# Transformer layer: two feed-forward blocks around three gated attention branches

A Trainium2 kernel in Tile, and a series of changes to it. Each change is traced through the code, then its result is given.

The kernel runs a feed-forward block, a layer norm, three gated attention branches (latent, dilated and memory), an output projection with a second norm, and a second feed-forward block with a third norm. Each operand of `mm3` is split from fp32 into a float32r high part and a remainder, and `mm3` adds three products in a PSUM bank taken from eight. `wload` brings weights in on the SP queue, and ScalarE and VectorE make the two parts. `manual_schedule` keeps PE and SP in the order of the code, while dependency tracking on tiles and slots orders the other engines. In each `LN`, `half` adds the residual and gathers statistics for 512 columns, and `vec` normalises the row.

## The inputs

The reference program's inputs, by name, type and shape:

~~~text
x: float32 [1, 512, 1024]
mem: float32 [1, 256, 1024]
w_in: float32 [1, 1024, 8736]
mla_q_norm: float32 [1, 256]
mla_kv_norm: float32 [1, 256]
w_uq: float32 [1, 256, 768]
w_ukv: float32 [1, 256, 1024]
w_mem_kv: float32 [1, 1024, 1024]
w_br_mla: float32 [1, 512, 1024]
w_br_dil: float32 [1, 512, 1024]
w_br_mem: float32 [1, 512, 1024]
w_o: float32 [1, 1024, 1024]
ffn1_w_gate: float32 [1, 1024, 2816]
ffn1_w_up: float32 [1, 1024, 2816]
ffn1_w_down: float32 [1, 2816, 1024]
ffn2_w_gate: float32 [1, 1024, 2816]
ffn2_w_up: float32 [1, 1024, 2816]
ffn2_w_down: float32 [1, 2816, 1024]
ln1_g: float32 [1, 1024]
ln1_b: float32 [1, 1024]
ln2_g: float32 [1, 1024]
ln2_b: float32 [1, 1024]
ln3_g: float32 [1, 1024]
ln3_b: float32 [1, 1024]
~~~

## The kernel

This version passes the check below.

~~~python
import math
from contextlib import ExitStack
import numpy as np
import concourse.bass as bass
import concourse.tile as tile
from concourse import mybir
F32 = mybir.dt.float32
F32R = mybir.dt.float32r
AF = mybir.ActivationFunctionType
OP = mybir.AluOpType
AX = mybir.AxisListType
PSUM = bass.MemoryType.PSUM
P = 128
D = 1024
S = 512
KT = D // P
TT = S // P
FF = 2816
NF = FF // P
ALPHA = 2.0 ** 0.25
EPS = 1e-5
NEG = -1.0e30
AHEAD = 200
C_Q, C_KV, C_KR, C_DIL, C_MQ, C_G = 0, 256, 512, 544, 5152, 5664
DSC = 128.0 ** -0.5
ASC = 96.0 ** -0.5
def build(tc, a, out):
    nc = tc.nc
    es = ExitStack()
    def pool(name, bufs=1, stack=es, **kw):
        if kw.get("space") is None:
            kw["reuse_waits"] = "tile"
        return stack.enter_context(tc.tile_pool(name=name, bufs=bufs, **kw))
    const = pool("const")
    wp = pool("wp")
    up = pool("up")
    sm = pool("sm")
    psp = pool("psp", space=PSUM)
    dram = pool("dram", space=bass.MemoryType.DRAM)
    ident = const.tile([P, P], F32, name="ident")
    mhalf = const.tile([P, 4], F32, name="mhalf")
    nc.vector.memset(mhalf, -0.5)
    h1_d = dram.tile([S, D], F32, name="h1_d")
    h2_d = dram.tile([S, D], F32, name="h2_d")
    mk_d = dram.tile([P, D], F32, name="mk_d")
    mv_d = dram.tile([P, D], F32, name="mv_d")
    def bank(name):
        return psp.tile([P, S], F32, name=name, tag="bank", bufs=8)
    def load(dst, src):
        nc.sync.dma_start(dst, src)
    def wload(src, n=D, hp=None, lp=None, eng=None, parts=1):
        with tc.high_priority(offset=AHEAD):
            raw = wp.tile([P, D], F32, name="raw", tag="raw", bufs=3)
            hi = wp.tile([P, D], F32R, name="whi", tag="whi", bufs=4) if hp is None else hp
            lo = wp.tile([P, D], F32R, name="wlo", tag="wlo", bufs=4) if lp is None else lp
            for i in range(parts):
                c = slice(i * n // parts, (i + 1) * n // parts)
                nc.sync.dma_start(raw[:, c], src[:, c])
            for i in range(parts):
                c = slice(i * n // parts, (i + 1) * n // parts)
                nc.scalar.activation(hi[:, c], raw[:, c], AF.Copy)
                (eng or nc.vector).tensor_tensor(out=lo[:, c], in0=raw[:, c], in1=hi[:, c].bitcast(F32), op=OP.subtract)
        return hi[:, :n], lo[:, :n]
    def split(hi, lo, src):
        nc.scalar.activation(hi, src, AF.Copy)
        nc.vector.tensor_tensor(out=lo, in0=src, in1=hi.bitcast(F32), op=OP.subtract)
    def mm3(ps, l, r, first, last, **kw):
        lh, ll = l
        rh, rl = r
        nc.tensor.matmul(ps, lh, rh, start=first, stop=False, **kw)
        nc.tensor.matmul(ps, lh, rl, start=False, stop=False, **kw)
        nc.tensor.matmul(ps, ll, rh, start=False, stop=last, **kw)
    def pick(t, *ix):
        return tuple(x[ix] for x in t)
    A = slice(None)
    def rstd_of(var, n, scale, eps, name):
        ve = sm.tile([P, n], F32, name=name + "_ve", tag=f"ve{n}", bufs=4)
        nc.vector.tensor_scalar(ve, var, scale, eps, op0=OP.mult, op1=OP.add)
        rs = sm.tile([P, n], F32, name=name + "_rs", tag=f"rs{n}", bufs=4)
        nc.gpsimd.tensor_tensor(out=rs, in0=ve, in1=mhalf[:, :n], op=OP.pow)
        return rs
    class LN:
        def __init__(self, name, stack, g, b, res, dst=None, spill=None, final=None):
            self.name, self.res, self.dst, self.spill, self.final = name, res, dst, spill, final
            self.pl = pool("ln_" + name, stack=stack)
            self.g = self.pl.tile([P, D], F32, name=name + "g")
            self.b = self.pl.tile([P, D], F32, name=name + "b")
            load(self.g, g.rearrange("(o d) -> o d", o=1).broadcast_to([P, D]))
            load(self.b, b.rearrange("(o d) -> o d", o=1).broadcast_to([P, D]))
            self.r, self.st, self.x = {}, {}, {}
        def pre(self, hf, toks):
            for t in toks:
                n = f"{self.name}{t}"
                x = self.pl.tile([P, S], F32, name=f"{n}x{hf}", tag="x", bufs=4)
                load(x, self.res[t * P:(t + 1) * P, hf * S:(hf + 1) * S])
                self.x[t, hf] = x
        def half(self, t, hf, ps):
            n = f"{self.name}{t}"
            if t not in self.r:
                self.r[t] = self.pl.tile([P, D], F32, name=n + "r", tag="r", bufs=4)
                self.st[t] = sm.tile([P, 2, 6], F32, name=n + "st", tag="st", bufs=6)
            r = self.r[t]
            c = slice(hf * S, (hf + 1) * S)
            nc.vector.scalar_tensor_tensor(out=r[:, c], in0=self.x[t, hf], scalar=2.0 * ALPHA, in1=ps, op0=OP.mult, op1=OP.add)
            nc.vector.bn_stats(self.st[t][:, hf], r[:, c])
        def vec(self, t, fast=False):
            n = f"{self.name}{t}"
            r = self.r[t]
            mv = sm.tile([P, 2], F32, name=n + "mv", tag="mv", bufs=4)
            nc.vector.bn_aggr(mv, self.st[t])
            rs = rstd_of(mv[:, 1:2], 1, 1.0, 4.0 * EPS, n)
            nm = sm.tile([P, 1], F32, name=n + "nm", tag="nm", bufs=4)
            nc.vector.scalar_tensor_tensor(out=nm, in0=mv[:, 0:1], scalar=-1.0, in1=rs, op0=OP.mult, op1=OP.mult)
            for hf in range(2):
                c = slice(hf * S, (hf + 1) * S)
                if fast and hf == 0:
                    nc.vector.scalar_tensor_tensor(out=r[:, c], in0=r[:, c], scalar=mv[:, 0:1], in1=self.g[:, c], op0=OP.subtract, op1=OP.mult)
                    nc.vector.scalar_tensor_tensor(out=r[:, c], in0=r[:, c], scalar=rs, in1=self.b[:, c], op0=OP.mult, op1=OP.add)
                else:
                    nc.scalar.activation(r[:, c], r[:, c], AF.Identity, bias=nm, scale=rs)
                    (nc.vector if fast else nc.gpsimd).tensor_tensor(out=r[:, c], in0=r[:, c], in1=self.g[:, c], op=OP.mult)
                    nc.vector.tensor_tensor(out=r[:, c], in0=r[:, c], in1=self.b[:, c], op=OP.add)
                if self.final is not None:
                    nc.sync.dma_start(self.final[t * P:(t + 1) * P, c], r[:, c])
        def spill_out(self, t):
            nc.sync.dma_start(self.spill[t * P:(t + 1) * P], self.r[t])
        def tr(self, t):
            r = self.r[t]
            for hf in range(2):
                tp = bank(f"{self.name}{t}tp")
                for j in range(4):
                    nc.tensor.transpose(tp[:, j * P:(j + 1) * P], r[:, hf * S + j * P:hf * S + (j + 1) * P], ident)
                o = pick(self.dst, A, slice(hf * 4, hf * 4 + 4), slice(t * P, (t + 1) * P))
                split(o[0], o[1], tp.rearrange("p (a b) -> p a b", b=P))
    def xpair(name):
        return (up.tile([P, KT, S], F32R, name=name + "h", tag="xh"), up.tile([P, KT, S], F32R, name=name + "l", tag="xl"))
    class FFN:
        def __init__(self, n, stack, xT, wgu, wd):
            self.n, self.xT, self.wgu, self.wd = n, xT, wgu, wd
            self.pl = pool("ffn" + n, stack=stack, side="right")
            self.h = {}
        def weight(self, f, j, parts=1):
            return [x.rearrange("p (k c) -> p k c", c=P) for x in wload(self.wgu[f, j], parts=parts)]
        def weights(self, f):
            return [self.weight(f, j) for j in range(2)]
        def mms(self, w, ps, c):
            for j in range(2):
                for k in range(KT):
                    mm3(ps[j][:, c], pick(w[j], A, k), pick(self.xT, A, k, c), k == 0, k == KT - 1)
        def act(self, f, ps):
            sg = self.pl.tile([P, S], F32, name=f"sg{f}", tag="sg", bufs=2)
            hv = self.pl.tile([P, S], F32, name=f"hv{f}", tag="hv", bufs=2)
            nc.scalar.activation(sg, ps[0], AF.Silu)
            nc.vector.tensor_tensor(out=hv, in0=ps[1], in1=sg, op=OP.mult)
            h = (self.pl.tile([P, S], F32R, name=f"hh{f}"), self.pl.tile([P, S], F32R, name=f"hl{f}"))
            split(h[0], h[1], hv)
            self.h[f] = h
        def tiles(self, f0, f1):
            for f in range(f0, f1):
                ps = [bank(f"gu{f}"), bank(f"gv{f}")]
                self.mms(self.weights(f), ps, A)
                self.act(f, ps)
        def down(self, hf, toks, done, order=range(NF // 2), have={}):
            ps = {t: bank(f"dn{t}") for t in toks}
            kept = {}
            for n, c in enumerate(order):
                kept[c] = w = have[c] if c in have else [x.rearrange("p (k c) -> p k c", c=S) for x in wload(self.wd[hf, c])]
                for j in range(2):
                    f = 2 * c + j
                    for t in toks:
                        mm3(ps[t], pick(self.h[f], A, slice(t * P, (t + 1) * P)), pick(w, A, j),
                            n == 0 and j == 0, n == NF // 2 - 1 and j == 1)
            for t in toks:
                done(t, hf, ps[t])
            return kept
    pe_order = ExitStack()
    pe_order.enter_context(tc.manual_schedule(engines={mybir.EngineType.PE, mybir.EngineType.SP}))
    xT = xpair("x")
    s_x = ExitStack()
    xp = pool("xraw", stack=s_x)
    def conv(hi, lo, raw):
        nc.scalar.activation(hi, raw, AF.Copy)
        nc.vector.tensor_tensor(out=lo, in0=raw, in1=hi.bitcast(F32), op=OP.subtract)
    xr = xp.tile([P, KT, S], F32, name="xr")
    wr = [xp.tile([P, D], F32, name=f"wr{j}") for j in range(2)]
    w0 = [[wp.tile([P, D], F32R, name="whi", tag="whi", bufs=4), wp.tile([P, D], F32R, name="wlo", tag="wlo", bufs=4)] for j in range(2)]
    s_ln = ExitStack()
    s_f = ExitStack()
    f1 = FFN("1", s_f, xT, a["wgu1"], a["wd1"])
    def xk(k0, k1):
        c0, c1 = k0 % 2 * S, (k1 - 1) % 2 * S + S
        nc.sync.dma_start(xr[:, k0:k1].rearrange("p k s -> p (k s)"), a["xT"][k0 // 2][:, c0:c1])
        conv(xT[0][:, k0:k1], xT[1][:, k0:k1], xr[:, k0:k1])
    def wk(j, c):
        nc.sync.dma_start(wr[j][:, c], a["wgu1"][0, j][:, c])
        conv(w0[j][0][:, c], w0[j][1][:, c], wr[j][:, c])
    xk(0, 1)
    wk(0, slice(0, 512))
    wk(1, slice(0, 512))
    xk(1, 2)
    xk(2, 4)
    wk(0, slice(512, 1024))
    wk(1, slice(512, 1024))
    xk(4, 6)
    xk(6, 8)
    load(ident, a["ident"])
    s_x.close()
    ps = [bank("gu0"), bank("gv0")]
    for k in range(KT):
        for j in range(2):
            mm3(ps[j], [x.rearrange("p (k c) -> p k c", c=P)[:, k] for x in w0[j]], pick(xT, A, k), k == 0, k == KT - 1)
    f1.act(0, ps)
    f1.tiles(1, NF)
    mT = xpair("mem")
    mT = [x.rearrange("p k s -> p (k s)")[:, :KT * 256].rearrange("p (k s) -> p k s", s=256) for x in mT]
    uT = xpair("u")
    ln1 = LN("a", s_ln, a["ln1_g"], a["ln1_b"], a["x"], dst=uT, spill=h1_d)
    ln1.pre(0, range(TT))
    f1.down(0, range(TT), ln1.half)
    ln1.pre(1, range(TT))
    for c in range(2):
        wload(a["memT"][c], hp=mT[0][:, 4 * c:4 * c + 4].rearrange("p k s -> p (k s)"),
              lp=mT[1][:, 4 * c:4 * c + 4].rearrange("p k s -> p (k s)"))
    held = []
    f1.down(1, range(TT), lambda *z: held.append(z))
    s_f.close()
    for t in range(TT):
        ln1.half(*held[t])
        if t > 0:
            ln1.vec(t - 1)
    ln1.vec(TT - 1)
    s_m = ExitStack()
    mp = pool("memkv", stack=s_m)
    mk = mp.tile([P, 4, 256], F32, name="mk")
    mv = mp.tile([P, 2, S], F32, name="mvv")
    for h in range(4):
        w = [x.rearrange("p (k c) -> p k c", c=P) for x in wload(a["wmk"][h])]
        ps = bank("mkps")
        for k in range(KT):
            mm3(ps[:, :256], pick(w, A, k), pick(mT, A, k), k == 0, k == KT - 1)
        nc.scalar.activation(mk[:, h], ps[:, :256], AF.Copy)
    vps = [bank("mvps") for _ in range(2)]
    for c in range(4):
        if c == 2:
            ln1.tr(0)
        w = [x.rearrange("p (k c) -> p k c", c=S) for x in wload(a["wmv"][c])]
        for j in range(2):
            k = 2 * c + j
            for b in range(2):
                mm3(vps[b], pick(mT, A, k, slice(b * P, (b + 1) * P)), pick(w, A, j), k == 0, k == KT - 1)
    for b in range(2):
        nc.scalar.activation(mv[:, b], vps[b], AF.Copy)
    s_acc = ExitStack()
    accp = pool("acc", stack=s_acc, side="right")
    acc = [accp.tile([P, S], F32, name=f"acc{f}") for f in range(KT)]
    def proj(src, name):
        w = [x.rearrange("p (k c) -> p k c", c=P) for x in wload(src)]
        ps = bank(name)
        for k in range(KT):
            mm3(ps, pick(w, A, k), pick(uT, A, k), k == 0, k == KT - 1)
        return ps
    def gate(b, f, dst):
        ps = proj(a["wg"][b, f], f"g{b}{f}")
        nc.scalar.activation(dst, ps, AF.Tanh, scale=0.5)
    class Gates:
        def __init__(self, b, tiles):
            self.todo = [(b, f, d) for f, d in tiles]
            self.k = 0
        def fill(self, n):
            while n > 0 and self.todo:
                b, f, d = self.todo[0]
                if self.k == 0:
                    self.w = [x.rearrange("p (k c) -> p k c", c=P) for x in wload(a["wg"][b, f])]
                    self.ps = bank(f"g{b}{f}")
                mm3(self.ps, pick(self.w, A, self.k), pick(uT, A, self.k), self.k == 0, self.k == KT - 1)
                self.k += 1
                n -= 1
                if self.k == KT:
                    self.k = 0
                    self.todo.pop(0)
                    nc.scalar.activation(d, self.ps, AF.Tanh, scale=0.5)
    wbr = {}
    def branch_y(b, f, oT):
        if f % 2 == 0:
            wbr[b] = [x.rearrange("p (f k c) -> p f k c", k=4, c=P) for x in wload(a["wbr"][b, f // 2])]
        ps = bank(f"y{b}{f}")
        for k in range(4):
            mm3(ps, pick(wbr[b], A, f % 2, k), pick(oT, A, k), k == 0, k == 3)
        return ps
    s_oa = ExitStack()
    oap = pool("oa", stack=s_oa, side="right")
    oA = (oap.tile([P, 4, S], F32R, name="oAh"), oap.tile([P, 4, S], F32R, name="oAl"))
    s_a = ExitStack()
    ap_ = pool("mlac", stack=s_a, side="right")
    cosT = ap_.tile([P, S], F32, name="cosT")
    sinT = ap_.tile([P, S], F32, name="sinT")
    gc = ap_.tile([P, S], F32, name="gc", tag="tmp", bufs=3)
    cT = (ap_.tile([P, 4, S], F32R, name="cTh"), ap_.tile([P, 4, S], F32R, name="cTl"))
    load(gc[:, :256], a["mla_q_norm"].rearrange("(o d) -> o d", o=1).broadcast_to([P, 256]))
    load(gc[:, 256:], a["mla_kv_norm"].rearrange("(o d) -> o d", o=1).broadcast_to([P, 256]))
    load(cosT, a["cosT"])
    load(sinT, a["sinT"])
    wc = [[x.rearrange("p (k c) -> p k c", c=S) for x in wload(a["wc"][c])] for c in range(4)]
    cns = {}
    def c_proj(t):
        ps = bank(f"c{t}")
        for k in range(KT):
            mm3(ps, pick(uT, A, k, slice(t * P, (t + 1) * P)), pick(wc[k // 2], A, k % 2), k == 0, k == KT - 1)
        cn = ap_.tile([P, S], F32, name=f"cn{t}", tag="tmp", bufs=3)
        ss = sm.tile([P, 2], F32, name=f"ss{t}", tag="ss", bufs=4)
        for j in range(2):
            nc.scalar.activation(cn[:, j * 256:(j + 1) * 256], ps[:, j * 256:(j + 1) * 256], AF.Square, accum_out=ss[:, j:j + 1])
        rs = rstd_of(ss, 2, 1.0 / 256, EPS, f"rc{t}")
        for j in range(2):
            q = slice(j * 256, (j + 1) * 256)
            nc.vector.scalar_tensor_tensor(out=cn[:, q], in0=ps[:, q], scalar=rs[:, j:j + 1], in1=gc[:, q], op0=OP.mult, op1=OP.mult)
        cns[t] = cn
    def c_tr(t):
        tp = bank(f"ct{t}")
        for j in range(4):
            nc.tensor.transpose(tp[:, j * P:(j + 1) * P], cns[t][:, j * P:(j + 1) * P], ident)
        o = pick(cT, A, A, slice(t * P, (t + 1) * P))
        split(o[0], o[1], tp.rearrange("p (a b) -> p a b", b=P))
    def k_rope():
        w = [x.rearrange("p (k c) -> p k c", c=64) for x in wload(a["wkr"], n=512)]
        ps = bank("kr")
        for k in range(KT):
            mm3(ps[:64], pick(w, A, k), pick(uT, A, k), k == 0, k == KT - 1)
        kr = aq.tile([32, 2, S], F32R, name="kr")
        r1 = ap_.tile([P, S], F32, name="kr1", tag="tmp", bufs=3)
        r2 = ap_.tile([P, S], F32, name="kr2", tag="tmp", bufs=3)
        nc.vector.tensor_tensor(out=r1[:32], in0=ps[:32], in1=cosT[:32], op=OP.mult)
        nc.vector.tensor_tensor(out=r2[:32], in0=ps[32:64], in1=sinT[32:64], op=OP.mult)
        nc.vector.tensor_tensor(out=r1[:32], in0=r1[:32], in1=r2[:32], op=OP.add)
        split(kr[:, 0], kr[:, 1], r1[:32])
        return kr
    def v_proj():
        w = [x.rearrange("p (k c) -> p k c", c=S) for x in wload(a["wmla"][3])]
        for t in range(TT):
            ps = bank(f"va{t}")
            for k in range(2):
                mm3(ps, pick(cT, A, 2 + k, slice(t * P, (t + 1) * P)), pick(w, A, k), k == 0, k == 1)
            split(vA[0][:, t], vA[1][:, t], ps)
    qk = {}
    rope = {}
    def mla_qk(pr, wts):
        wq, wk = wts
        tiles = {}
        for h in (2 * pr, 2 * pr + 1):
            q = aq.tile([96, 2, S], F32R, name=f"q{h}", tag="q", bufs=3)
            k = aq.tile([96, 2, S], F32R, name=f"k{h}", tag="k", bufs=3)
            tiles[h] = (q, k)
            nc.gpsimd.dma_start(k[64:96], kr)
            i = h % 4
            nc.gpsimd.dma_start(q[64:96], rope[h // 4][32 * i:32 * i + 32])
        for w, ci, which in ((wq, 0, 0), (wk, 2, 1)):
            ps = bank(f"qk{pr}")
            for k in range(2):
                mm3(ps, pick(w, A, k), pick(cT, A, ci + k), k == 0, k == 1)
            for j in range(2):
                tl = tiles[2 * pr + j][which]
                split(tl[:64, 0], tl[:64, 1], ps[64 * j:64 * j + 64])
        qk.update(tiles)
    def mla_rope(g, wr, ws):
        p1, p2 = bank(f"rp{g}"), bank(f"rs{g}")
        for w, ps in ((wr, p1), (ws, p2)):
            for k in range(2):
                mm3(ps, pick(w, A, k), pick(cT, A, k), k == 0, k == 1)
        r1 = ap_.tile([P, S], F32, name=f"r1{g}", tag="tmp", bufs=3)
        r2 = ap_.tile([P, S], F32, name=f"r2{g}", tag="tmp", bufs=3)
        nc.vector.tensor_tensor(out=r1, in0=p1, in1=cosT, op=OP.mult)
        nc.vector.tensor_tensor(out=r2, in0=p2, in1=sinT, op=OP.mult)
        nc.vector.tensor_tensor(out=r1, in0=r1, in1=r2, op=OP.add)
        r = aq.tile([P, 2, S], F32R, name=f"rope{g}", tag="rope", bufs=1)
        split(r[:, 0], r[:, 1], r1)
        rope[g] = r
    def mla_chunk(c):
        h, l = [x.rearrange("p (g k c) -> p g k c", g=4, c=P) for x in wload(a["wmla"][c])]
        return [(h[:, g], l[:, g]) for g in range(4)]
    def softmax_rows(ps, pt, n, scale, tag):
        mx = sm.tile([P, 1], F32, name=tag + "mx", tag="mx", bufs=8)
        nb = sm.tile([P, 1], F32, name=tag + "nb", tag="nb", bufs=8)
        dn = sm.tile([P, 1], F32, name=tag + "dn", tag="dn", bufs=8)
        nc.vector.reduce_max(mx, ps, axis=AX.X)
        nc.vector.tensor_scalar(nb, mx, -scale, None, op0=OP.mult)
        nc.scalar.activation(pt, ps, AF.Exp, bias=nb, scale=scale, accum_out=dn)
        rc = sm.tile([P, 1], F32, name=tag + "rc", tag="rc", bufs=8)
        nc.vector.reciprocal(rc, dn)
        nc.vector.tensor_scalar(pt, pt, rc, None, op0=OP.mult)
    pA, tA = {}, {}
    def mla_scores(h):
        q, k = qk[h]
        pA[h] = []
        for t in range(TT):
            ps = bank(f"s{h}{t}")
            c = slice(t * P, (t + 1) * P)
            mm3(ps, (q[:, 0, c], q[:, 1, c]), (k[:, 0], k[:, 1]), True, True)
            pt = aq.tile([P, S], F32, name=f"p{h}{t}", tag="pm", bufs=4)
            softmax_rows(ps, pt, S, ASC, f"m{h}{t}")
            pA[h].append(pt)
    def mla_tr(h):
        tA[h] = []
        for b in range(4):
            tp = bank(f"pt{h}{b}")
            for t in range(TT):
                nc.tensor.transpose(tp[:, t * P:(t + 1) * P], pA[h][t][:, b * P:(b + 1) * P], ident)
            hi = aq.tile([P, S], F32R, name=f"pth{h}{b}", tag="pt", bufs=7)
            lo = aq.tile([P, S], F32R, name=f"ptl{h}{b}", tag="pt", bufs=7)
            split(hi, lo, tp)
            tA[h].append((hi, lo))
    def mla_pv(h):
        po = bank(f"o{h}")
        for b in range(4):
            mm3(po[:64], pick(vA, A, b, slice(h * 64, h * 64 + 64)), tA[h][b], b == 0, b == 3)
        r = slice(64 * (h % 2), 64 * (h % 2) + 64)
        split(oA[0][r, h // 2], oA[1][r, h // 2], po[:64])
    ln1.tr(1)
    c_proj(0)
    ln1.tr(2)
    c_proj(1)
    c_tr(0)
    ln1.tr(3)
    c_proj(2)
    nc.sync.dma_start(mk_d, mk.rearrange("p h s -> p (h s)"))
    nc.sync.dma_start(mv_d, mv.rearrange("p h s -> p (h s)"))
    for t in range(TT):
        ln1.spill_out(t)
    s_m.close()
    c_tr(1)
    c_proj(3)
    c_tr(2)
    s_ln.close()
    aq = pool("mla", stack=s_a, side="right")
    vA = (aq.tile([P, 4, S], F32R, name="vAh"), aq.tile([P, 4, S], F32R, name="vAl"))
    kr = k_rope()
    c_tr(3)
    ga = Gates(0, enumerate(acc))
    ga.fill(8)
    c0 = mla_chunk(0)
    mla_rope(0, c0[2], c0[3])
    v_proj()
    mla_qk(0, (c0[0], c0[1]))
    ga.fill(8)
    mla_scores(0)
    for h in range(8):
        if h == 0:
            c1 = mla_chunk(1)
            mla_qk(1, (c1[0], c1[1]))
        if h == 1:
            c2 = mla_chunk(2)
            mla_rope(1, c2[0], c2[1])
        if h == 2:
            mla_qk(2, (c1[2], c1[3]))
        if h == 4:
            mla_qk(3, (c2[2], c2[3]))
        if h > 0:
            mla_pv(h - 1)
        ga.fill(6)
        mla_tr(h)
        if h + 1 < 8:
            mla_scores(h + 1)
    s_a.close()
    s_b = ExitStack()
    bp = pool("dil", stack=s_b)
    vB = {}
    ue = (bp.tile([P, KT, P], F32R, name="ueh"), bp.tile([P, KT, P], F32R, name="uel"))
    for j in range(2):
        nc.gpsimd.dma_start(ue[j][:, :, 64:], uT[j][:, :, :64])
        nc.gpsimd.dma_start(ue[j][:, :, :64], uT[j][:, :, S - 64:])
    def dil_v(hp):
        w1 = [[x.rearrange("p (k c) -> p k c", c=S) for x in wload(a["wv1"][hp, c])] for c in range(4)]
        v1 = (bp.tile([P, 4, S], F32R, name=f"v1h{hp}", tag="v1h"), bp.tile([P, 4, S], F32R, name=f"v1l{hp}", tag="v1l"))
        for r in range(4):
            ps = bank(f"v1{r}")
            for k in range(KT):
                l = [x[:, k].rearrange("p (j r) -> p r j", r=4)[:, r] for x in uT]
                mm3(ps, l, pick(w1[k // 2], A, k % 2), k == 0, k == KT - 1)
            split(v1[0][:, r], v1[1][:, r], ps)
            if hp == 0 and r == 0:
                mla_pv(7)
        w0 = [[x.rearrange("p (k c) -> p k c", c=256) for x in wload(a["wv0"][hp, c])] for c in range(2)]
        v0 = (bp.tile([P, 4, 256], F32R, name=f"v0h{hp}", tag="v0h"), bp.tile([P, 4, 256], F32R, name=f"v0l{hp}", tag="v0l"))
        for e2 in range(2):
            ps = bank(f"v0{e2}")
            for e in (2 * e2, 2 * e2 + 1):
                o = ps[:, (e % 2) * 256:(e % 2) * 256 + 256]
                for k in range(KT):
                    l = pick(uT, A, k, slice(64 + P * e, 64 + P * e + P)) if e < 3 else pick(ue, A, k)
                    mm3(o, l, pick(w0[k // 4], A, k % 4), k == 0, k == KT - 1)
            split(v0[0][:, 2 * e2:2 * e2 + 2].rearrange("p a b -> p (a b)"), v0[1][:, 2 * e2:2 * e2 + 2].rearrange("p a b -> p (a b)"), ps)
        vB[hp] = (v0, v1)
    qkB = {}
    def dil_proj(g, h, j):
        ps = proj(a["wdqk"][h, g, j], f"dp{g}{h}{j}")
        hi = bp.tile([P, S], F32R, name=f"dh{g}{h}{j}", tag="dqk", bufs=14)
        lo = bp.tile([P, S], F32R, name=f"dl{g}{h}{j}", tag="dqk", bufs=14)
        if g == 0:
            split(hi, lo, ps)
        else:
            split(hi.rearrange("p (r j) -> p r j", r=4), lo.rearrange("p (r j) -> p r j", r=4), ps.rearrange("p (j r) -> p r j", r=4))
        qkB[g, h, j] = (hi, lo)
    def span(side, t):
        return (64, 256) if side == 0 and t == 0 else (0, 192) if side == 0 and t == 3 else (0, 256)
    stB, pB, tB = {}, {}, {}
    def dil_scores(h):
        bias = bp.tile([P, 512], F32, name=f"bias{h}", tag="bias", bufs=1)
        nc.gpsimd.dma_start(bias, a["dbias"][h])
        st = sm.tile([P, 2, 4, 2, 2], F32, name=f"dst{h}", tag="dst", bufs=2)
        nm = sm.tile([P, 2, 4], F32, name=f"dnm{h}", tag="dnm", bufs=2)
        pts = [bp.tile([P, 4, 256], F32, name=f"dp{i}{h}", tag="dp", bufs=2) for i in range(2)]
        nc.gpsimd.memset(pts[0][:, 0, :64], 0.0)
        nc.gpsimd.memset(pts[0][:, 3, 192:], 0.0)
        for side in range(2):
            pt = pts[side]
            for t2 in range(2):
                ps = bank(f"ds{h}{side}{t2}")
                for t in (2 * t2, 2 * t2 + 1):
                    c = slice(t * P, (t + 1) * P)
                    o = (t % 2) * 256
                    lo, hi = span(side, t)
                    if side == 0:
                        k0 = t * P - 64
                        mm3(ps[:, o + lo:o + hi], pick(qkB[0, h, 0], A, c), pick(qkB[0, h, 1], A, slice(k0 + lo, k0 + hi)), True, True)
                    else:
                        for g in (1, 2):
                            oo = o + (g - 1) * P
                            mm3(ps[:, oo:oo + P], pick(qkB[g, h, 0], A, c), pick(qkB[g, h, 1], A, c), True, True)
                for t in (2 * t2, 2 * t2 + 1):
                    o = (t % 2) * 256
                    lo, hi = span(side, t)
                    nc.vector.tensor_tensor_reduce(out=pt[:, t, lo:hi], in0=ps[:, o + lo:o + hi], in1=bias[:, side * 256 + lo:side * 256 + hi],
                                                   op0=OP.add, op1=OP.max, scale=1.0, scalar=NEG, accum_out=st[:, side, t, 0, 0:1])
                    nc.vector.tensor_scalar(nm[:, side, t:t + 1], st[:, side, t, 0, 0:1], -DSC, None, op0=OP.mult)
                    nc.scalar.activation(pt[:, t, lo:hi], pt[:, t, lo:hi], AF.Exp, bias=nm[:, side, t:t + 1], scale=DSC,
                                         accum_out=st[:, side, t, 0, 1:2])
        d0 = dram.tile([S, 2], F32, name=f"x0{h}")
        d1 = dram.tile([S, 2], F32, name=f"x1{h}")
        nc.gpsimd.dma_start(d0.rearrange("(t p) c -> p t c", p=P), st[:, 0, :, 0])
        nc.gpsimd.dma_start(d1.rearrange("(j r) c -> j r c", r=4), st[:, 1, :, 0])
        nc.gpsimd.dma_start(st[:, 1, :, 1], d0.rearrange("(j r) c -> j r c", r=4))
        nc.gpsimd.dma_start(st[:, 0, :, 1], d1.rearrange("(t p) c -> p t c", p=P))
        stB[h], pB[h] = st, pts
    def dil_mix(h):
        v = stB[h].rearrange("p s t o c -> p (s t) o c")
        mm = sm.tile([P, 8], F32, name=f"mm{h}", tag="mm", bufs=2)
        nc.vector.tensor_tensor(out=mm, in0=v[:, :, 0, 0], in1=v[:, :, 1, 0], op=OP.max)
        df = sm.tile([P, 8, 2], F32, name=f"df{h}", tag="df", bufs=2)
        for o in range(2):
            nc.vector.tensor_tensor(out=df[:, :, o], in0=v[:, :, o, 0], in1=mm, op=OP.subtract)
        nc.scalar.activation(df, df, AF.Exp, scale=DSC)
        z2 = sm.tile([P, 8, 2], F32, name=f"z2{h}", tag="z2", bufs=2)
        nc.vector.tensor_tensor(out=z2, in0=df, in1=v[:, :, :, 1], op=OP.mult)
        z = sm.tile([P, 8], F32, name=f"z{h}", tag="z", bufs=2)
        nc.vector.tensor_tensor(out=z, in0=z2[:, :, 0], in1=z2[:, :, 1], op=OP.add)
        nc.vector.reciprocal(z, z)
        nc.vector.tensor_tensor(out=z, in0=z, in1=df[:, :, 0], op=OP.mult)
        for side, pt in enumerate(pB[h]):
            for t in range(4):
                lo, hi = span(side, t)
                nc.vector.tensor_scalar(pt[:, t, lo:hi], pt[:, t, lo:hi], z[:, side * 4 + t:side * 4 + t + 1], None, op0=OP.mult)
    lay = [[[(0, 128), (1, 0), (1, 128), (2, 0)], [(2, 128), (3, 0), (0, 0), (3, 128)]],
           [[(0, 0), (1, 0), (2, 0), (3, 0)], [(0, 128), (1, 128), (2, 128), (3, 128)]]]
    def dil_tr(h):
        tB[h] = []
        for side in range(2):
            for i in range(2):
                nm = f"t{side}{h}{i}"
                tp = bank(nm)
                for n, (t, c) in enumerate(lay[side][i]):
                    nc.tensor.transpose(tp[:, n * P:(n + 1) * P], pB[h][side][:, t, c:c + P], ident)
                hi = bq.tile([P, S], F32R, name=nm + "h", tag="dpt", bufs=8)
                lo = bq.tile([P, S], F32R, name=nm + "l", tag="dpt", bufs=8)
                split(hi, lo, tp)
                tB[h].append((hi, lo))
    def dil_pv(h):
        v0, v1 = vB[h // 2]
        T = tB[h]
        hc = slice((h % 2) * P, (h % 2) * P + P)
        o0 = bank(f"do0{h}")
        jobs = [(0, 0, 256, 0, slice(0, 256)), (1, 128, 384, 0, slice(256, 512)), (2, 256, 512, 1, slice(0, 256)),
                (3, 0, 128, 1, slice(256, 384)), (3, 384, 512, 1, slice(384, 512))]
        for i, (e, q0, q1, b, cs) in enumerate(jobs):
            mm3(o0[:, q0:q1], pick(v0, A, e, hc), pick(T[b], A, cs), i == 0, i == 4, skip_group_check=True)
        o1 = bank(f"do1{h}")
        for r in range(4):
            c = slice(r * P, (r + 1) * P)
            for g in range(2):
                vc = slice(g * 256 + (h % 2) * P, g * 256 + (h % 2) * P + P)
                mm3(o1[:, c], pick(v1, A, r, vc), pick(T[2 + g], A, c), g == 0, g == 1)
        os = bq.tile([P, S], F32, name=f"os{h}", tag="os", bufs=1)
        nc.scalar.activation(os, o0, AF.Copy)
        nc.vector.tensor_tensor(out=os.rearrange("p (j r) -> p j r", r=4), in0=o1.rearrange("p (r j) -> p j r", r=4),
                                in1=os.rearrange("p (j r) -> p j r", r=4), op=OP.add)
        split(oB[0][:, h], oB[1][:, h], os)
    def y_a(f):
        ps = branch_y(0, f, oA)
        nc.vector.scalar_tensor_tensor(out=acc[f], in0=acc[f], scalar=1.0, in1=ps, op0=OP.add, op1=OP.mult)
    dil_v(0)
    for f in range(6):
        y_a(f)
    for g in range(3):
        for j in range(2):
            dil_proj(g, 0, j)
    y_a(6)
    y_a(7)
    s_oa.close()
    s_ob = ExitStack()
    obp = pool("ob", stack=s_ob, side="right")
    oB = (obp.tile([P, 4, S], F32R, name="oBh"), obp.tile([P, 4, S], F32R, name="oBl"))
    sgB = {}
    def gate_b(f):
        sgB[f] = obp.tile([P, S], F32, name=f"sgB{f}", tag="sgB", bufs=4)
        gate(1, f, sgB[f])
    def y_b(f):
        ps = branch_y(1, f, oB)
        nc.vector.scalar_tensor_tensor(out=sgB[f], in0=sgB[f], scalar=1.0, in1=ps, op0=OP.add, op1=OP.mult)
        nc.vector.tensor_tensor(out=acc[f], in0=acc[f], in1=sgB[f], op=OP.add)
    s_q = ExitStack()
    bq = pool("dilq", stack=s_q, side="right")
    gb = Gates(1, [])
    for h in range(4):
        dil_scores(h)
        if h < 3:
            for g in range(2):
                for j in range(2):
                    dil_proj(g, h + 1, j)
        else:
            for f in range(3):
                sgB[f] = obp.tile([P, S], F32, name=f"sgB{f}", tag="sgB", bufs=4)
                gb.todo.append((1, f, sgB[f]))
            gb.fill(20)
        dil_mix(h)
        dil_tr(h)
        if h < 3:
            dil_proj(2, h + 1, 0)
            dil_proj(2, h + 1, 1)
        else:
            gb.fill(4)
        dil_pv(h)
        if h == 1:
            dil_v(1)
    s_q.close()
    s_b.close()
    s_c = ExitStack()
    ocp = pool("oc", stack=s_c)
    oC = (ocp.tile([P, 4, S], F32R, name="oCh"), ocp.tile([P, 4, S], F32R, name="oCl"))
    s_m = ExitStack()
    cp = pool("mem", stack=s_m)
    kC = (cp.tile([P, D], F32R, name="kCh"), cp.tile([P, D], F32R, name="kCl"))
    vC = (cp.tile([P, D], F32R, name="vCh"), cp.tile([P, D], F32R, name="vCl"))
    qC, pC, tC, sgC = {}, {}, {}, {}
    def mem_q(h):
        ps = proj(a["wmq"][h], f"mq{h}")
        q = (cp.tile([P, S], F32R, name=f"mqh{h}", tag="mqh", bufs=2), cp.tile([P, S], F32R, name=f"mql{h}", tag="mql", bufs=2))
        split(q[0], q[1], ps)
        qC[h] = q
    def mem_scores(h):
        pt = cp.tile([P, 4, 256], F32, name=f"mp{h}", tag="mp", bufs=2)
        for t2 in range(2):
            ps = bank(f"ms{h}{t2}")
            for t in (2 * t2, 2 * t2 + 1):
                o = slice((t % 2) * 256, (t % 2) * 256 + 256)
                mm3(ps[:, o], pick(qC[h], A, slice(t * P, (t + 1) * P)), pick(kC, A, slice(h * 256, h * 256 + 256)), True, True)
            for t in (2 * t2, 2 * t2 + 1):
                o = slice((t % 2) * 256, (t % 2) * 256 + 256)
                softmax_rows(ps[:, o], pt[:, t], 256, DSC, f"c{h}{t}")
        pC[h] = pt
    def mem_tr(h):
        tC[h] = []
        for b in range(2):
            tp = bank(f"mt{h}{b}")
            for t in range(4):
                nc.tensor.transpose(tp[:, t * P:(t + 1) * P], pC[h][:, t, b * P:(b + 1) * P], ident)
            hi = cp.tile([P, S], F32R, name=f"mth{h}{b}", tag="mth", bufs=4)
            lo = cp.tile([P, S], F32R, name=f"mtl{h}{b}", tag="mtl", bufs=4)
            split(hi, lo, tp)
            tC[h].append((hi, lo))
    def mem_pv(h):
        po = bank(f"mo{h}")
        for b in range(2):
            mm3(po, pick(vC, A, slice(b * S + h * P, b * S + h * P + P)), tC[h][b], b == 0, b == 1)
        split(oC[0][:, h], oC[1][:, h], po)
    def gate_c(f):
        sgC[f] = ocp.tile([P, S], F32, name=f"sgC{f}", tag="sgC", bufs=6)
        gate(2, f, sgC[f])
    def y_c(f):
        ps = branch_y(2, f, oC)
        nc.vector.scalar_tensor_tensor(out=sgC[f], in0=sgC[f], scalar=1.0, in1=ps, op0=OP.add, op1=OP.mult)
        nc.vector.tensor_tensor(out=acc[f], in0=acc[f], in1=sgC[f], op=OP.add)
        split(mg[0][:, f], mg[1][:, f], acc[f])
    mem_q(0)
    wload(mk_d, hp=kC[0], lp=kC[1])
    wload(mv_d, hp=vC[0], lp=vC[1])
    gate_b(3)
    y_b(0)
    mem_scores(0)
    y_b(1)
    gate_b(4)
    mem_tr(0)
    mem_q(1)
    mem_pv(0)
    y_b(2)
    mem_scores(1)
    y_b(3)
    gate_b(5)
    mem_tr(1)
    mem_q(2)
    mem_pv(1)
    y_b(4)
    mem_scores(2)
    gate_b(6)
    y_b(5)
    mem_tr(2)
    mem_q(3)
    mem_pv(2)
    gate_b(7)
    mem_scores(3)
    y_b(6)
    y_b(7)
    gate_c(0)
    mem_tr(3)
    gate_c(1)
    mem_pv(3)
    s_m.close()
    s_ob.close()
    s_w = ExitStack()
    mgp = pool("merged", stack=s_w, side="right")
    mg = (mgp.tile([P, KT, S], F32R, name="mgh"), mgp.tile([P, KT, S], F32R, name="mgl"))
    for f in range(2, 6):
        gate_c(f)
    for f in range(KT):
        y_c(f)
        if f + 6 < KT:
            gate_c(f + 6)
    s_c.close()
    s_l2 = ExitStack()
    h2T = xpair("h2")
    ln2 = LN("b", s_l2, a["ln2_g"], a["ln2_b"], h1_d, dst=h2T, spill=h2_d)
    def wo(ts_, hf, ps, c):
        w = [x.rearrange("p (k c) -> p k c", c=S) for x in wload(a["wo"][hf, c])]
        if c == 1:
            ln2.pre(hf, ts_)
        for j in range(2):
            k = 2 * c + j
            for t in ts_:
                mm3(ps[t, hf], pick(mg, A, k, slice(t * P, (t + 1) * P)), pick(w, A, j), k == 0, k == KT - 1)
        if c == 3:
            for t in ts_:
                ln2.half(t, hf, ps[t, hf])
    ps = {(t, hf): bank(f"wo{t}{hf}") for t in (0, 1) for hf in range(2)}
    for hf in range(2):
        for c in range(4):
            wo((0, 1), hf, ps, c)
    ln2.vec(0)
    ln2.vec(1)
    ps = {(t, 0): bank(f"wo{t}0") for t in (2, 3)}
    for c in range(4):
        wo((2, 3), 0, ps, c)
    ps.update({(t, 1): bank(f"wo{t}1") for t in (2, 3)})
    for c in range(3):
        wo((2, 3), 1, ps, c)
    ln2.tr(0)
    ln2.tr(1)
    wo((2, 3), 1, ps, 3)
    s_w.close()
    s_acc.close()
    s_f = ExitStack()
    f2 = FFN("2", s_f, h2T, a["wgu2"], a["wd2"])
    ln2.vec(2)
    ln2.vec(3)
    NS = 2
    ws = [f2.weights(f) for f in range(NS)]
    pss = [[bank(f"hg{f}"), bank(f"hu{f}")] for f in range(NS)]
    for f in range(NS):
        f2.mms(ws[f], pss[f], slice(0, 256))
    ln2.tr(2)
    ln2.tr(3)
    for t in range(TT):
        ln2.spill_out(t)
    for f in range(NS):
        f2.mms(ws[f], pss[f], slice(256, 512))
        f2.act(f, pss[f])
    s_l2.close()
    f2.tiles(NS, NF)
    s_l3 = ExitStack()
    ln3 = LN("c", s_l3, a["ln3_g"], a["ln3_b"], h2_d, final=out)
    ln3.pre(0, range(TT))
    f2.down(0, range(TT), ln3.half)
    ln3.pre(1, range(TT))
    def last(t, hf, ps):
        ln3.half(t, hf, ps)
        ln3.vec(t, fast=t == 3)
    kept = f2.down(1, range(3), last)
    tail = list(range(NF // 2 - 4, NF // 2))
    f2.down(1, range(3, 4), last, order=tail + list(range(NF // 2 - 4)), have={c: kept[c] for c in tail})
    s_f.close()
    s_l3.close()
    pe_order.close()
    es.close()
def _pack(inputs):
    f = lambda n: np.ascontiguousarray(np.asarray(inputs[n], np.float32))
    x = f("x").reshape(S, D)
    mem = f("mem").reshape(256, D)
    w_in = f("w_in")[0]
    def fm(w):
        return np.ascontiguousarray(w.reshape(KT, P, -1, P).transpose(2, 1, 0, 3)).reshape(-1, P, D)
    def tm(w):
        n = w.shape[0] // 256
        return np.ascontiguousarray(w.reshape(n, 2, P, S).transpose(0, 2, 1, 3)).reshape(n, P, D)
    A = {}
    A["x"] = x
    A["xT"] = tm(np.ascontiguousarray(x.T))
    A["memT"] = np.ascontiguousarray(mem.T.reshape(2, 4, P, 256).transpose(0, 2, 1, 3)).reshape(2, P, D)
    for i in (1, 2):
        g, u, d = (f(f"ffn{i}_w_{n}")[0] for n in ("gate", "up", "down"))
        A[f"wgu{i}"] = np.stack([fm(g), fm(u)], 1)
        A[f"wd{i}"] = np.stack([tm(np.ascontiguousarray(d[:, :S])), tm(np.ascontiguousarray(d[:, S:]))])
    mkv = f("w_mem_kv")[0]
    A["wmk"] = fm(mkv[:, :S])
    A["wmv"] = tm(np.ascontiguousarray(mkv[:, S:]))
    A["wc"] = tm(np.ascontiguousarray(w_in[:, :512]))
    kr = w_in[:, C_KR:C_KR + 32]
    kr2 = np.concatenate([kr, kr[:, 16:], kr[:, :16]], 1)
    A["wkr"] = np.ascontiguousarray(kr2.reshape(KT, P, 64).transpose(1, 0, 2)).reshape(P, 512)
    uq = f("w_uq")[0].reshape(256, 8, 96)
    ukv = f("w_ukv")[0].reshape(256, 8, 128)
    def c2(w):
        return w.reshape(2, P, P).transpose(1, 0, 2).reshape(P, 256)
    qn = [c2(uq[:, 2 * i:2 * i + 2, :64].reshape(256, P)) for i in range(4)]
    kn = [c2(ukv[:, 2 * i:2 * i + 2, :64].reshape(256, P)) for i in range(4)]
    rp = [c2(uq[:, 4 * i:4 * i + 4, 64:].reshape(256, P)) for i in range(2)]
    sw = [c2(np.concatenate([uq[:, 4 * i:4 * i + 4, 80:], uq[:, 4 * i:4 * i + 4, 64:80]], 2).reshape(256, P)) for i in range(2)]
    vv = tm(np.ascontiguousarray(ukv[:, :, 64:].reshape(256, 512)))[0]
    A["wmla"] = np.stack([np.concatenate(z, 1) for z in ([qn[0], kn[0], rp[0], sw[0]], [qn[1], kn[1], qn[2], kn[2]],
                                                         [rp[1], sw[1], qn[3], kn[3]], [vv])])
    A["wg"] = fm(w_in[:, C_G:]).reshape(3, KT, P, D)
    A["wbr"] = np.stack([np.ascontiguousarray(f(n)[0].reshape(4, P, 4, 2, P).transpose(2, 1, 3, 0, 4)).reshape(4, P, D)
                         for n in ("w_br_mla", "w_br_dil", "w_br_mem")])
    dil = w_in[:, C_DIL:C_MQ].reshape(D, 3, 3, 4, P)
    A["wdqk"] = np.stack([np.stack([np.stack([fm(dil[:, j, g, h])[0] for j in range(2)]) for g in range(3)]) for h in range(4)])
    v = dil[:, 2]
    A["wv0"] = np.stack([np.ascontiguousarray(v[:, 0, 2 * i:2 * i + 2].reshape(2, 4, P, 256).transpose(0, 2, 1, 3)).reshape(2, P, D) for i in range(2)])
    A["wv1"] = np.stack([tm(np.concatenate([v[:, g, 2 * i:2 * i + 2].reshape(D, 256) for g in (1, 2)], 1)) for i in range(2)])
    A["wmq"] = fm(w_in[:, C_MQ:C_G])
    wo = f("w_o")[0]
    A["wo"] = np.stack([tm(np.ascontiguousarray(wo[:, :S])), tm(np.ascontiguousarray(wo[:, S:]))])
    for n in ("ln1_g", "ln1_b", "ln2_g", "ln2_b", "ln3_g", "ln3_b", "mla_q_norm", "mla_kv_norm"):
        A[n] = f(n)[0]
    A["ident"] = np.eye(P, dtype=np.float32)
    pos = np.arange(S, dtype=np.float32)
    inv = (np.float32(1.0) / (np.float32(10000.0) ** (np.arange(0, 32, 2, dtype=np.float32) / np.float32(32)))).astype(np.float32)
    ang = (pos[:, None] * inv[None, :]).astype(np.float32)
    cos, sin = np.cos(ang).T, np.sin(ang).T
    A["cosT"] = np.ascontiguousarray(np.tile(np.concatenate([cos, cos], 0), (4, 1))).astype(np.float32)
    A["sinT"] = np.ascontiguousarray(np.tile(np.concatenate([-sin, sin], 0), (4, 1))).astype(np.float32)
    p = np.arange(P)[:, None]
    j = np.arange(256)[None, :]
    slopes = 2.0 ** (-8.0 * np.arange(1, 13) / 12.0)
    r = np.sqrt(128.0)
    b = np.empty((4, P, 512), np.float64)
    for h in range(4):
        dlt = np.abs(p + 64 - j)
        b[h, :, :256] = np.where(dlt <= 64, -slopes[h] * dlt * r, NEG)
        dlt = np.abs(p - j[:, :P])
        b[h, :, 256:384] = np.where(dlt <= 64, -slopes[4 + h] * 4 * dlt * r, NEG)
        b[h, :, 384:] = np.where(dlt % 4 == 0, -slopes[8 + h] * 4 * dlt * r, NEG)
    A["dbias"] = b.astype(np.float32)
    return A
def kernel(**inputs):
    import concourse.bacc as bacc
    from concourse.bass_utils import run_bass_kernel_spmd
    arrays = _pack(inputs)
    nc = bacc.Bacc("TRN2", target_bir_lowering=False, num_devices=1)
    aps = {k: nc.dram_tensor("in_" + k, v.shape, F32, kind="ExternalInput").ap() for k, v in arrays.items()}
    out = nc.dram_tensor("out_0_dram", (S, D), F32, kind="ExternalOutput").ap()
    with tile.TileContext(nc) as tc:
        build(tc, aps, out)
    r = run_bass_kernel_spmd(nc, [{"in_" + k: v for k, v in arrays.items()}], core_ids=[0])
    return r.results[0]["out_0_dram"].reshape(1, S, D)
~~~

## The check

Each version is built for the chip and then run in the instruction-level simulator with its race detector on. The run must end, and the outputs must be finite and agree with the reference within bounds. A version can fail by a data race (a PSUM bank conflict among them), a semaphore race, a deadlock, NaN or inf, wrong values, a read of memory that it has not written, or a refusal by the build. The simulator fills memory that was never written with NaN and refuses most reads of bytes that still belong to an earlier tile. Tile gives a tile its slot at its first write; tiles of one tag take their slots in the order in which the code first writes them, while other ready work may be reordered; a deadlock over slots is found when the kernel is built.

## Change 1, to the kernel above

~~~diff
--- before.py
+++ after.py
@@ -80,8 +80,8 @@
         nc.gpsimd.tensor_tensor(out=rs, in0=ve, in1=mhalf[:, :n], op=OP.pow)
         return rs
     class LN:
-        def __init__(self, name, stack, g, b, res, dst=None, spill=None, final=None):
-            self.name, self.res, self.dst, self.spill, self.final = name, res, dst, spill, final
+        def __init__(self, name, stack, g, b, res, dst=None, spill=None):
+            self.name, self.res, self.dst, self.spill = name, res, dst, spill
             self.pl = pool("ln_" + name, stack=stack)
             self.g = self.pl.tile([P, D], F32, name=name + "g")
             self.b = self.pl.tile([P, D], F32, name=name + "b")
@@ -120,8 +120,8 @@
                     nc.scalar.activation(r[:, c], r[:, c], AF.Identity, bias=nm, scale=rs)
                     (nc.vector if fast else nc.gpsimd).tensor_tensor(out=r[:, c], in0=r[:, c], in1=self.g[:, c], op=OP.mult)
                     nc.vector.tensor_tensor(out=r[:, c], in0=r[:, c], in1=self.b[:, c], op=OP.add)
-                if self.final is not None:
-                    nc.sync.dma_start(self.final[t * P:(t + 1) * P, c], r[:, c])
+                if fast:
+                    nc.sync.dma_start(self.spill[t * P:(t + 1) * P, c], r[:, c])
         def spill_out(self, t):
             nc.sync.dma_start(self.spill[t * P:(t + 1) * P], self.r[t])
         def tr(self, t):
@@ -160,10 +160,12 @@
                 ps = [bank(f"gu{f}"), bank(f"gv{f}")]
                 self.mms(self.weights(f), ps, A)
                 self.act(f, ps)
-        def down(self, hf, toks, done, order=range(NF // 2), have={}):
+        def down(self, hf, toks, done, order=range(NF // 2), have={}, mid=None):
             ps = {t: bank(f"dn{t}") for t in toks}
             kept = {}
             for n, c in enumerate(order):
+                if n == 5 and mid is not None:
+                    mid()
                 kept[c] = w = have[c] if c in have else [x.rearrange("p (k c) -> p k c", c=S) for x in wload(self.wd[hf, c])]
                 for j in range(2):
                     f = 2 * c + j
@@ -215,14 +217,12 @@
     mT = [x.rearrange("p k s -> p (k s)")[:, :KT * 256].rearrange("p (k s) -> p k s", s=256) for x in mT]
     uT = xpair("u")
     ln1 = LN("a", s_ln, a["ln1_g"], a["ln1_b"], a["x"], dst=uT, spill=h1_d)
-    ln1.pre(0, range(TT))
-    f1.down(0, range(TT), ln1.half)
-    ln1.pre(1, range(TT))
+    f1.down(0, range(TT), ln1.half, mid=lambda: ln1.pre(0, range(TT)))
     for c in range(2):
         wload(a["memT"][c], hp=mT[0][:, 4 * c:4 * c + 4].rearrange("p k s -> p (k s)"),
               lp=mT[1][:, 4 * c:4 * c + 4].rearrange("p k s -> p (k s)"))
     held = []
-    f1.down(1, range(TT), lambda *z: held.append(z))
+    f1.down(1, range(TT), lambda *z: held.append(z), mid=lambda: ln1.pre(1, range(TT)))
     s_f.close()
     for t in range(TT):
         ln1.half(*held[t])
@@ -735,11 +735,8 @@
     s_c.close()
     s_l2 = ExitStack()
     h2T = xpair("h2")
-    ln2 = LN("b", s_l2, a["ln2_g"], a["ln2_b"], h1_d, dst=h2T, spill=h2_d)
     def wo(ts_, hf, ps, c):
         w = [x.rearrange("p (k c) -> p k c", c=S) for x in wload(a["wo"][hf, c])]
-        if c == 1:
-            ln2.pre(hf, ts_)
         for j in range(2):
             k = 2 * c + j
             for t in ts_:
@@ -748,17 +745,27 @@
             for t in ts_:
                 ln2.half(t, hf, ps[t, hf])
     ps = {(t, hf): bank(f"wo{t}{hf}") for t in (0, 1) for hf in range(2)}
-    for hf in range(2):
-        for c in range(4):
-            wo((0, 1), hf, ps, c)
+    for c in range(3):
+        wo((0, 1), 0, ps, c)
+    ln2 = LN("b", s_l2, a["ln2_g"], a["ln2_b"], h1_d, dst=h2T, spill=h2_d)
+    ln2.pre(0, (0, 1))
+    wo((0, 1), 0, ps, 3)
+    for c in range(4):
+        wo((0, 1), 1, ps, c)
+        if c == 0:
+            ln2.pre(1, (0, 1))
     ln2.vec(0)
     ln2.vec(1)
     ps = {(t, 0): bank(f"wo{t}0") for t in (2, 3)}
     for c in range(4):
         wo((2, 3), 0, ps, c)
+        if c == 1:
+            ln2.pre(0, (2, 3))
     ps.update({(t, 1): bank(f"wo{t}1") for t in (2, 3)})
     for c in range(3):
         wo((2, 3), 1, ps, c)
+        if c == 1:
+            ln2.pre(1, (2, 3))
     ln2.tr(0)
     ln2.tr(1)
     wo((2, 3), 1, ps, 3)
@@ -783,14 +790,15 @@
     s_l2.close()
     f2.tiles(NS, NF)
     s_l3 = ExitStack()
-    ln3 = LN("c", s_l3, a["ln3_g"], a["ln3_b"], h2_d, final=out)
-    ln3.pre(0, range(TT))
-    f2.down(0, range(TT), ln3.half)
-    ln3.pre(1, range(TT))
+    ln3 = LN("c", s_l3, a["ln3_g"], a["ln3_b"], h2_d, spill=out)
+    f2.down(0, range(TT), ln3.half, mid=lambda: ln3.pre(0, range(TT)))
     def last(t, hf, ps):
         ln3.half(t, hf, ps)
+        if t == 3:
+            for i in range(3):
+                ln3.spill_out(i)
         ln3.vec(t, fast=t == 3)
-    kept = f2.down(1, range(3), last)
+    kept = f2.down(1, range(3), last, mid=lambda: ln3.pre(1, range(TT)))
     tail = list(range(NF // 2 - 4, NF // 2))
     f2.down(1, range(3, 4), last, order=tail + list(range(NF // 2 - 4)), have={c: kept[c] for c in tail})
     s_f.close()
~~~

The change moves the `pre` loads of `ln1` and `ln3` into `down` through a `mid` callback, creates `ln2` after three `wo` calls, and stores `ln3` rows through `spill` instead of `final`. Two things are to be checked: whether each `pre` finds its "x" slots unused or released by `half` calls that do not wait behind it, and whether every row of `out` is stored once after `vec` has normalised it.

`order` has `NF // 2` = 11 chunks, so `mid` runs at `n == 5` of each `down` that has one. For `ln1`, `pre(0, ...)` fills four unused slots. `pre(1, ...)` takes them again in the second `f1.down`; their readers are the four `half(t, 0, ...)` calls closing the first, which need no load later than the `wd1[0, c]` ones, all earlier on SP. For `ln3`, the four readers close `f2.down(0, ...)` and need no load later than the `wd2[0, c]` ones, also earlier. `ln2` takes two slots per `pre`: the first two calls fill four, `pre(0, (2, 3))` follows `half` of tokens 0 and 1 with `hf` 0, and `pre(1, (2, 3))` follows theirs with `hf` 1. `wo` uses the name `ln2` only at `c == 3`, after its assignment. No reader waits behind the load that needs its slot.

`vec` stores only under `if fast:`, true for `ln3` at `t == 3` alone: two stores of 512 columns, each after its half's last write. Row blocks 0 to 2 leave by `spill_out(i)`, coded after their `vec` calls, 1024 columns each. All four blocks of `out` are written once, normalised.

Verdict: it passes the check.

Result: the version passed the check.

## Change 2, to the kernel above

~~~diff
--- before.py
+++ after.py
@@ -87,25 +87,24 @@
             self.b = self.pl.tile([P, D], F32, name=name + "b")
             load(self.g, g.rearrange("(o d) -> o d", o=1).broadcast_to([P, D]))
             load(self.b, b.rearrange("(o d) -> o d", o=1).broadcast_to([P, D]))
-            self.r, self.st, self.x = {}, {}, {}
-        def pre(self, hf, toks):
-            for t in toks:
-                n = f"{self.name}{t}"
-                x = self.pl.tile([P, S], F32, name=f"{n}x{hf}", tag="x", bufs=4)
-                load(x, self.res[t * P:(t + 1) * P, hf * S:(hf + 1) * S])
-                self.x[t, hf] = x
+            self.r, self.st = {}, {}
+        def pre(self, t):
+            n = f"{self.name}{t}"
+            x = self.pl.tile([P, D], F32, name=n + "x", tag="x", bufs=2)
+            load(x, self.res[t * P:(t + 1) * P])
+            r = self.pl.tile([P, D], F32, name=n + "r", tag="r", bufs=4)
+            self.r[t] = (x, r)
+            self.st[t] = sm.tile([P, 2, 6], F32, name=n + "st", tag="st", bufs=6)
         def half(self, t, hf, ps):
-            n = f"{self.name}{t}"
             if t not in self.r:
-                self.r[t] = self.pl.tile([P, D], F32, name=n + "r", tag="r", bufs=4)
-                self.st[t] = sm.tile([P, 2, 6], F32, name=n + "st", tag="st", bufs=6)
-            r = self.r[t]
+                self.pre(t)
+            x, r = self.r[t]
             c = slice(hf * S, (hf + 1) * S)
-            nc.vector.scalar_tensor_tensor(out=r[:, c], in0=self.x[t, hf], scalar=2.0 * ALPHA, in1=ps, op0=OP.mult, op1=OP.add)
+            nc.vector.scalar_tensor_tensor(out=r[:, c], in0=x[:, c], scalar=2.0 * ALPHA, in1=ps, op0=OP.mult, op1=OP.add)
             nc.vector.bn_stats(self.st[t][:, hf], r[:, c])
         def vec(self, t, fast=False):
             n = f"{self.name}{t}"
-            r = self.r[t]
+            r = self.r[t][1]
             mv = sm.tile([P, 2], F32, name=n + "mv", tag="mv", bufs=4)
             nc.vector.bn_aggr(mv, self.st[t])
             rs = rstd_of(mv[:, 1:2], 1, 1.0, 4.0 * EPS, n)
@@ -123,9 +122,9 @@
                 if self.final is not None:
                     nc.sync.dma_start(self.final[t * P:(t + 1) * P, c], r[:, c])
         def spill_out(self, t):
-            nc.sync.dma_start(self.spill[t * P:(t + 1) * P], self.r[t])
+            nc.sync.dma_start(self.spill[t * P:(t + 1) * P], self.r[t][1])
         def tr(self, t):
-            r = self.r[t]
+            r = self.r[t][1]
             for hf in range(2):
                 tp = bank(f"{self.name}{t}tp")
                 for j in range(4):
@@ -215,9 +214,7 @@
     mT = [x.rearrange("p k s -> p (k s)")[:, :KT * 256].rearrange("p (k s) -> p k s", s=256) for x in mT]
     uT = xpair("u")
     ln1 = LN("a", s_ln, a["ln1_g"], a["ln1_b"], a["x"], dst=uT, spill=h1_d)
-    ln1.pre(0, range(TT))
     f1.down(0, range(TT), ln1.half)
-    ln1.pre(1, range(TT))
     for c in range(2):
         wload(a["memT"][c], hp=mT[0][:, 4 * c:4 * c + 4].rearrange("p k s -> p (k s)"),
               lp=mT[1][:, 4 * c:4 * c + 4].rearrange("p k s -> p (k s)"))
@@ -738,8 +735,6 @@
     ln2 = LN("b", s_l2, a["ln2_g"], a["ln2_b"], h1_d, dst=h2T, spill=h2_d)
     def wo(ts_, hf, ps, c):
         w = [x.rearrange("p (k c) -> p k c", c=S) for x in wload(a["wo"][hf, c])]
-        if c == 1:
-            ln2.pre(hf, ts_)
         for j in range(2):
             k = 2 * c + j
             for t in ts_:
@@ -784,9 +779,7 @@
     f2.tiles(NS, NF)
     s_l3 = ExitStack()
     ln3 = LN("c", s_l3, a["ln3_g"], a["ln3_b"], h2_d, final=out)
-    ln3.pre(0, range(TT))
     f2.down(0, range(TT), ln3.half)
-    ln3.pre(1, range(TT))
     def last(t, hf, ps):
         ln3.half(t, hf, ps)
         ln3.vec(t, fast=t == 3)
~~~

The change replaces the half-row residual tiles of `LN` with one full-row tile per token, in two "x" slots, loaded from `half` on first use. Two things are to be checked: whether two "x" slots suffice for the tokens whose `x` is still to be read by `half` with `hf` 1, and whether `vec`, `tr` and `spill_out` all take the result tile from the pair in `self.r`.

Tag "x" has `bufs=2`, and one tile now serves both halves of a token, so its last reader is `half(t, 1, ...)`. The first `f1.down(0, range(TT), ln1.half)` calls `half` for tokens 0, 1, 2 and 3 in turn, and each call reaches `self.pre(t)`. Tokens 0 and 1 take the two slots. The load for token 2 then needs one of them back.

Token 0's slot is freed by `ln1.half(*held[0])`, which reads a bank of the second `f1.down`. That bank needs matmuls on weights from `wload(self.wd[1, c])`. These loads stand on SP behind token 2's `load(x, ...)`, and `manual_schedule` holds SP to code order. The load waits for the slot, the slot for `half`, `half` for the matmuls, and the matmuls for loads behind the waiting one. The circle is closed with both slots held.

`vec`, `tr` and `spill_out` all take `self.r[t][1]`, so the pair is used rightly. `ln3` asks for four tokens in two slots in the same way, but `ln1` comes first in the code.

Verdict: it deadlocks.

Result: the version deadlocked.

~~~text
DeadlockException: Deadlock detected!
Tile a2x_2010 (needed by I-2011, InstDMACopy from kernel.py::50) is waiting for a slot of tag 'x' of pool 'ln_a' (bufs=2); all of that tag's slots are held by a0x_1998, a1x_2004.
If the tiles on a line above must be live at the same time, raise bufs= for their tag or give some of them another tag.
  line 869, in kernel: with tile.TileContext(nc) as tc:
~~~

## Change 3, on top of change 1

~~~diff
--- before.py
+++ after.py
@@ -217,12 +217,14 @@
     mT = [x.rearrange("p k s -> p (k s)")[:, :KT * 256].rearrange("p (k s) -> p k s", s=256) for x in mT]
     uT = xpair("u")
     ln1 = LN("a", s_ln, a["ln1_g"], a["ln1_b"], a["x"], dst=uT, spill=h1_d)
-    f1.down(0, range(TT), ln1.half, mid=lambda: ln1.pre(0, range(TT)))
+    ln1.pre(0, range(TT))
+    f1.down(0, range(TT), ln1.half)
+    ln1.pre(1, range(TT))
     for c in range(2):
         wload(a["memT"][c], hp=mT[0][:, 4 * c:4 * c + 4].rearrange("p k s -> p (k s)"),
               lp=mT[1][:, 4 * c:4 * c + 4].rearrange("p k s -> p (k s)"))
     held = []
-    f1.down(1, range(TT), lambda *z: held.append(z), mid=lambda: ln1.pre(1, range(TT)))
+    f1.down(1, range(TT), lambda *z: held.append(z))
     s_f.close()
     for t in range(TT):
         ln1.half(*held[t])
~~~

The change moves the two `ln1.pre` calls out of the `mid` callbacks, placing one before the first `f1.down` and one directly after it. Two things are to be checked: whether the "x" slots needed by `ln1.pre(1, range(TT))` are released by `ln1.half` without needing later SP loads, and whether `ln1.pre(0, range(TT))` can get its memory before any `wd1` load is issued.

`ln1.pre(1, range(TT))` stands on SP directly after the first `f1.down` and needs all four "x" slots. They hold the `hf` 0 tiles, read by the four `ln1.half` calls that end that `down`. Each such call also reads a bank summed over 11 chunks, and the loads `wd1[0, 0]` to `wd1[0, 10]` all precede the `pre` on SP. `half` writes "r" and "st" tiles, four of each, with 4 and 6 slots. Nothing it needs is loaded later, so SP waits for the halves and then goes on to `memT` and `wd1[1, c]`.

`ln1.pre(0, range(TT))` writes the first four tiles of the tag, so no earlier "x" tile holds a slot. The pool may lie where "xraw" was. Its tiles `xr` and `wr` are read only by the `conv` calls, whose inputs come from `xk` and `wk` loads far ahead on SP. Those conversions finish without any `wd1` load, so `pre(0, ...)` gets its memory and SP moves on. The second `f1.down` leaves `mid` at `None`, and `held` is consumed after the `hf` 1 tiles have been loaded.

Verdict: it passes the check.

Result: the version passed the check.
